# A change to a kernel

A Trainium2 kernel in Tile for eight cores. Each change is traced through the code before it is run; then its result is given, and at the end why.

## The inputs

From the reference program:

~~~python
D_MODEL = 2048
BATCH = 1
SEQ = 256
DEPTH = 1
CHUNK = 64
Q_BLOCK = 128
MIX_WIDTH = D_MODEL
EPS = 1e-6
MLA_HEADS = 8
MLA_Q_LORA = 512
MLA_KV_LORA = 256
MLA_NOPE = 128
MLA_ROPE = 64
MLA_V = 128
ROPE_BASE = 10000.0
SB_HEADS = 8
SB_DIM = 64
FOX_HEADS = 8
FOX_DIM = 64
IN_SIZES = (MLA_Q_LORA, MLA_KV_LORA, MLA_ROPE, 3 * SB_HEADS * SB_DIM, 3 * FOX_HEADS * FOX_DIM, FOX_HEADS)
IN_WIDTH = MLA_Q_LORA + MLA_KV_LORA + MLA_ROPE + 3 * SB_HEADS * SB_DIM + 3 * FOX_HEADS * FOX_DIM + FOX_HEADS
OUT_SIZES = (MLA_HEADS * MLA_V, SB_HEADS * SB_DIM, FOX_HEADS * FOX_DIM)
D_FF = 4 * D_MODEL
kernel_name = 'hybrid_mla_stickbreak_fox_block'
_drawn_inputs = setup_float32
def setup_float32(seed: int = 0) -> dict:
    key = jax.random.key(0)
    ks = jax.random.split(key, 20)
    n = jax.random.normal
    f32 = jnp.float32
    L, D = DEPTH, D_MODEL
    return {
        'x': n(ks[0], (BATCH, SEQ, D), f32),
        'c': n(ks[1], (BATCH, D), f32),
        'w_ada': n(ks[2], (L, D, 6 * D), f32) * (0.5 * D ** -0.5),
        'b_ada': n(ks[3], (L, 6 * D), f32) * 0.01,
        'norm_mix': 1.0 + 0.02 * n(ks[4], (L, D), f32),
        'w_in': n(ks[5], (L, D, IN_WIDTH), f32) * D ** -0.5,
        'q_norm': 1.0 + 0.02 * n(ks[6], (L, MLA_Q_LORA), f32),
        'w_uq': n(ks[7], (L, MLA_Q_LORA, MLA_HEADS * (MLA_NOPE + MLA_ROPE)), f32) * MLA_Q_LORA ** -0.5,
        'kv_norm': 1.0 + 0.02 * n(ks[8], (L, MLA_KV_LORA), f32),
        'w_ukv': n(ks[9], (L, MLA_KV_LORA, MLA_HEADS * (MLA_NOPE + MLA_V)), f32) * MLA_KV_LORA ** -0.5,
        'b_forget': 0.1 * n(ks[10], (L, FOX_HEADS), f32),
        'out_norm': 1.0 + 0.02 * n(ks[11], (L, MIX_WIDTH), f32),
        'w_out': n(ks[12], (L, MIX_WIDTH, D), f32) * MIX_WIDTH ** -0.5,
        'norm_ffn': 1.0 + 0.02 * n(ks[13], (L, D), f32),
        'w_ff1': n(ks[14], (L, D, D_FF), f32) * D ** -0.5,
        'w_ff2': n(ks[15], (L, D_FF, D), f32) * D_FF ** -0.5,
        'final_norm': 1.0 + 0.02 * n(ks[16], (D,), f32),
    }
def setup_float32(seed=0):
    import zlib
    import numpy as np
    out = dict(_drawn_inputs(seed))
    spreads = {}
    factors = {'b_ada': 2.997,
     'norm_mix': 8.0,
     'q_norm': 8.0,
     'kv_norm': 8.0,
     'b_forget': 8.0,
     'out_norm': 21.845,
     'norm_ffn': 16.76,
     'final_norm': 24.563}
    for name, (base, spread) in spreads.items():
        noise = np.random.default_rng([zlib.crc32(name.encode()), seed]).standard_normal(out[name].shape)
        drawn = base * np.exp(spread * noise) if base else spread * noise
        out[name] = __import__('jax').numpy.asarray(drawn.astype(out[name].dtype))
    for name, factor in factors.items():
        out[name] = (out[name] * factor).astype(out[name].dtype)
    return out
def setup_inputs():
    return {k: jnp.asarray(v).astype(jnp.bfloat16) for k, v in setup_float32(0).items()}
~~~

## The kernel

This version passes the check below.

~~~python
from contextlib import ExitStack
import numpy as np
import concourse.bass as bass
import concourse.tile as tile
from concourse import mybir
CORES = ("core_a", "core_b", "hbm")
BF = mybir.dt.bfloat16
F16 = mybir.dt.float16
F32 = mybir.dt.float32
ACT = mybir.ActivationFunctionType
OP = mybir.AluOpType
AX = mybir.AxisListType
ET = mybir.EngineType
EPS = 1e-6
NEG = -1e30
def input_shard_spec():
    return {
        "w_uq": (None, None, CORES),
        "w_ukv": (None, None, CORES),
        "w_out": (None, None, CORES),
        "norm_mix": (None, CORES),
        "norm_ffn": (None, CORES),
        "w_ff1": (None, None, CORES),
        "w_ff2": (None, CORES, None),
        "final_norm": (CORES,),
        "b_forget": (None, CORES),
    }
def rope_table():
    pos = np.arange(256, dtype=np.float32)
    inv = np.float32(10000.0) ** (-np.arange(0, 64, 2, dtype=np.float32) / np.float32(64))
    ang = pos[:, None] * inv[None, :].astype(np.float32)
    c, s = np.cos(ang).T, np.sin(ang).T
    return np.concatenate([c, c, s, s], axis=0).astype(np.float16)
def gate_rows():
    m = np.zeros((8, 128), np.float16)
    m[np.arange(8), 120 + np.arange(8)] = 1.0
    return m
def kernel(tc: tile.TileContext, ins: dict, outs: list) -> None:
    nc = tc.nc
    out = outs[0]
    V, S, G, T = nc.vector, nc.scalar, nc.gpsimd, nc.tensor
    table = nc.inline_tensor(rope_table())
    gates = nc.inline_tensor(gate_rows())
    def mm(o, lhsT, rhs, start, stop):
        return T.matmul(o, lhsT, rhs, start=start, stop=stop, skip_group_check=True)
    with ExitStack() as late:
        late.enter_context(tc.manual_schedule(engines={ET.SP, ET.PE, ET.Activation, ET.DVE, ET.Pool}))
        sp = late.enter_context(tc.sbuf_pool(name="sb", bufs=1))
        pp = late.enter_context(tc.psum_pool(name="ps", bufs=4))
        def sb(shape, dt, name):
            return sp.tile(shape, dt, name=name, tag=name)
        early = tc.sbuf_pool(name="early", bufs=1)
        ep = early.__enter__()
        def eb(shape, dt, name, tag=None, bufs=1):
            return ep.tile(shape, dt, name=name, tag=tag or name, bufs=bufs)
        def acc(name, shape=(128, 512), dt=F32):
            return pp.tile(list(shape), dt, name=name, tag="acc")
        def tmp(name, shape=(128, 512), dt=F32):
            return pp.tile(list(shape), dt, name=name, tag="tmp")
        S.preload_act_table_set("natural_log_exp_and_others")
        cb = sb([128, 16], BF, "cb")
        S.dma_start(out=cb[:], in_=ins["c"][0].rearrange("(p k) -> p k", k=16))
        wukv = sb([128, 2, 256], BF, "wukv")
        S.dma_start(out=wukv[:], in_=ins["w_ukv"][0].rearrange("(k p) n -> p k n", p=128))
        vr = sb([14, 128], BF, "vr")
        pid = nc.sync.partition_id()
        pid_v = nc.vector.partition_id()
        pid_g = nc.gpsimd.partition_id()
        chain = []
        def after(d, i):
            tc.add_manual_dep(d.ins, i.ins.name,
                              mybir.DependencyInfo(mybir.DependencyClass.Sync, mybir.DependencyReason.DATA),
                              reason="keeps the DMA queues free for an exchange")
        def ld(o, i, depth=4, hold=None):
            d = nc.sync.dma_start(out=o, in_=i)
            if len(chain) >= depth:
                after(d, chain[-depth])
            if hold is not None:
                after(d, hold)
            chain.append(d)
            return d
        xo = sb([128, 2, 256], BF, "xo")
        nc.sync.dma_start(out=xo[:], in_=ins["x"][0].rearrange("(t p) n -> p t n", p=128)[:, :, bass.ds(pid * 256, 256)])
        wada = ins["w_ada"][0].rearrange("(p k) n -> p k n", k=16)
        def ada_tile(blk):
            return eb([128, 16, 256], BF, f"wa{blk}", tag="wa", bufs=4)
        def ada_load(blk, k0=0, k1=16, step=4, **kw):
            for k in range(k0, k1, step):
                ld(wa[blk][:, k:k + step, :], wada[:, k:k + step, bass.ds(pid * 256 + blk * 2048, 256)], **kw)
        wa = {b: ada_tile(b) for b in (1, 0)}
        pid_s = nc.scalar.partition_id()
        bada = ins["b_ada"][0].rearrange("(b n) -> b n", b=6)
        for j in range(2):
            S.dma_start(out=vr[2 + 6 * j:8 + 6 * j, :], in_=bada[:, bass.ds(pid_s * 256 + j * 128, 128)])
        S.dma_start(out=vr[0:2, :], in_=ins["norm_mix"][0].rearrange("(k p) -> k p", p=128))
        for k0, k1 in ((0, 8), (8, 13), (13, 16)):
            for b in (1, 0):
                ada_load(b, k0, k1, k1 - k0, depth=99)
        win = ins["w_in"][0].rearrange("(r j p) n -> p j r n", p=128, j=2)
        wm = eb([128, 2, 8, 128], BF, "wm")
        for j in range(2):
            ld(wm[:, j, :, :], win[:, j, :, bass.ds(pid * 128 + ((pid + 1) >> 3) * 2888, 128)], depth=99)
        w3 = eb([128, 2, 8, 384], BF, "w3")
        wuq = sb([128, 4, 256], BF, "wuq")
        gsel = sb([128, 1], F16, "gsel")
        vr2 = sb([4, 128], BF, "vr2")
        gr = sb([8, 128], BF, "gr")
        V.memset(gr[:], 1.0)
        bfg = sb([128, 1], BF, "bfg")
        cs = sb([128, 256], F16, "cs")
        wo = sb([128, 16, 256], BF, "wo")
        w1 = sb([128, 8, 2, 1024], BF, "w1")
        w1src = ins["w_ff1"][0].rearrange("(r j p) n -> p r j n", p=128, j=2)
        w2a = sb([128, 8, 1024], BF, "w2a")
        w2src = ins["w_ff2"][0].rearrange("(k p) n -> p k n", p=128)
        def w2_load(dst, n):
            for k in (0, 2, 4, 6):
                ld(dst[:, k:k + 2, (n % 2) * 512:(n % 2) * 512 + 512], w2src[:, k:k + 2, n * 512:(n + 1) * 512])
        def w3_load(j, hold):
            for r0 in (0, 4):
                ld(w3[:, j, r0:r0 + 4, :], win[:, j, r0:r0 + 4, bass.ds(pid * 384 + 832, 384)], hold=hold)
                hold = None
        def loads_attention(hold):
            ld(wuq[:, :, 0:192], ins["w_uq"][0].rearrange("(k p) n -> p k n", p=128), hold=hold)
            nc.sync.dma_start(out=cs[:], in_=table[:, :])
            wa[2] = ada_tile(2)
            ada_load(2, 0, 12)
        def wo_load(b, hold=None):
            if b:
                ld(wo[b * 64 - 64:b * 64, 8:16, :],
                   ins["w_out"][0, 512 + b * 512:1024 + b * 512, :].rearrange("(r p) n -> p r n", p=64), hold=hold)
                return
            for r0 in (0, 4):
                ld(wo[:, r0:r0 + 4, :], ins["w_out"][0, r0 * 128:r0 * 128 + 512, :].rearrange("(r p) n -> p r n", p=128))
        def loads_rest(hold):
            ada_load(2, 12, 16, hold=hold)
            wo_load(0)
            wa[4] = ada_tile(4)
            ada_load(4)
            wo_load(1)
            wo_load(2)
            wa[3] = ada_tile(3)
            ada_load(3)
        def w1_load(j, rs, hold=None):
            for r in rs:
                ld(w1[:, r, j, :], w1src[:, r, j, :], hold=hold)
                hold = None
        def loads_ffn(hold):
            w1_load(0, range(5, 8), hold)
            w1_load(1, range(8))
            w2_load(w2a, 0)
            w2_load(w2a, 1)
        def select(t, pat, base, mul, op, f):
            G.affine_select(out=t, in_=t, pattern=pat, compare_op=op, fill=f, base=base, channel_multiplier=mul)
        def const(shape, dt, name, fill, sel=()):
            t = sb(shape, dt, name)
            G.memset(t[:], fill)
            for a in sel:
                select(t[:], *a)
            return t
        a2s = sb([128, 8, 256], F16, "a2s")
        V.memset(a2s[:], 0.0)
        eps = sb([128, 1], F32, "eps")
        V.memset(eps[:], EPS)
        one1 = sb([128, 1], F32, "one1")
        V.memset(one1[:], 1.0)
        ones = sb([128, 128], BF, "ones")
        V.memset(ones[:], 1.0)
        ident = const([128, 128], BF, "ident", 1.0, [([[-1, 128]], 0, 1, OP.is_equal, 0.0)])
        ident16 = sb([128, 128], F16, "ident16")
        V.tensor_copy(ident16[:], ident[:])
        ssx_all = sb([128, 8, 2], F32, "ssx_all")
        h_all = [sb([128, 8, 256], F16, f"h_all{j}") for j in range(2)]
        pg = sb([128, 8, 256], F16, "pg")
        ssp_all = sb([8, 256], F32, "ssp_all")
        a2r = sb([128, 8, 256], F16, "a2r")
        ob_all = sb([128, 8, 256], BF, "ob_all")
        oa_all = sb([128, 8, 256], BF, "oa_all")
        ss_all = sb([8, 256], F32, "ss_all")
        rs_all = [sb([128, 8, 256], BF, f"rs_all{h}") for h in range(2)]
        ss3_all = [sb([128, 8, 1], F32, f"ss3_all{h}") for h in range(2)]
        yfin = [sb([128, 8, 258], BF, f"yfin{h}") for h in range(2)]
        y_all = [t[:, :, 0:257] for t in yfin]
        fin = [t[:, :, 0:256] for t in yfin]
        shared = [ssx_all, *h_all, pg, ssp_all, a2r, ob_all, oa_all, ss_all, *rs_all, *ss3_all, *yfin]
        with tc.collective(replica_groups=[list(range(8))], sems=17, shared_outs=[t[:] for t in shared]) as cc:
            sems = list(cc.sems)
            def send(dst, src, repeat=None, rearrange=None):
                sem = sems.pop(0)
                inc = cc.remote_dma_broadcast_einops(dst, src, remote_sem=sem, repeat=repeat, rearrange=rearrange)
                cc.wait_inc(sem, inc, acquire=[dst])
            GATHER = "R p f -> S p R f"
            SCATTER = "R p S f -> S p R f"
            ssx = sb([128, 2], F32, "ssx")
            for t in range(2):
                xj = sb([128, 256], BF, f"xj{t}")
                V.scalar_tensor_tensor(out=xj[:], in0=xo[:, t, :], scalar=1.0, in1=xo[:, t, :], op0=OP.mult, op1=OP.mult,
                                       accum_out=ssx[:, t:t + 1])
            send(ssx_all[:], ssx[:], repeat=GATHER)
            identf = const([128, 128], F32, "identf", 1.0, [([[-1, 128]], 0, 1, OP.is_equal, 0.0)])
            nones = const([128, 128], BF, "nones", -1.0)
            mcaus = const([128, 128], BF, "mcaus", 0.0, [([[-1, 128]], 0, 1, OP.is_ge, NEG)])
            mchunk = const([128, 128], BF, "mchunk", 0.0)
            G.memset(mchunk[0:64, 64:128], NEG)
            mstrict = const([128, 128], BF, "mstrict", 0.0, [([[1, 128]], 0, -1, OP.is_gt, NEG)])
            nrev = const([128, 128], BF, "nrev", -1.0, [([[-1, 128]], 0, 1, OP.is_ge, 0.0)])
            ptri = sb([128, 256], F16, "ptri")
            G.memset(ptri[:], 1.0)
            select(ptri[:, 0:128], [[1, 128]], 0, -1, OP.is_ge, 0.0)
            ce = sb([128, 16], F32, "ce")
            S.activation(ce[:], cb[:], ACT.Exp, scale=-1.0)
            V.tensor_scalar_add(ce[:], ce[:], 1.0)
            V.reciprocal(ce[:], ce[:])
            ca = sb([128, 16], F16, "ca")
            V.tensor_mul(ca[:], ce[:], cb[:])
            mps = acc("mps")
            def mod_steps(k0, k1):
                for k in range(k0, k1):
                    for j in range(4):
                        mm(mps[:, j:j + 1], wa[1 - j // 2][:, k, (j % 2) * 128:(j % 2) * 128 + 128], ca[:, k:k + 1],
                           k == 0 and j == 0, k == 15)
            mod_steps(0, 8)
            rx = sb([128, 2], F32, "rx")
            V.reduce_sum(rx[:], ssx_all[:].rearrange("p r t -> p t r"), axis=AX.X)
            S.activation(rx[:], rx[:], ACT.Ln, scale=1.0 / 2048, bias=eps[:])
            S.activation(rx[:], rx[:], ACT.Exp, scale=-0.5)
            S.dma_start(out=gr[0:4, :], in_=ins["q_norm"][0].rearrange("(k p) -> k p", p=128))
            S.dma_start(out=gr[4:6, :], in_=ins["kv_norm"][0].rearrange("(k p) -> k p", p=128))
            S.dma_start(out=vr2[2:4, :], in_=ins["norm_ffn"][0].rearrange("(k p) -> k p", p=128))
            S.dma_start(out=bfg[:], in_=ins["b_forget"][:, :].to_broadcast([128, 1]))
            S.dma_start(out=gsel[:], in_=gates[bass.ds(pid_s, 1), :].rearrange("o p -> p o"))
            onorm = ins["out_norm"]
            S.dma_start(out=vr2[0:1, :], in_=onorm[:, bass.ds(pid_s * 128, 128)])
            S.dma_start(out=vr2[1:2, :].rearrange("o (a n) -> o a n", a=2),
                        in_=onorm[:, 1024:2048].rearrange("o (a n) -> o a n", a=2)[:, :, bass.ds(pid_s * 64, 64)])
            xs = sb([128, 2, 256], F16, "xs")
            for t in range(2):
                V.tensor_scalar(xs[:, t, :], xo[:, t, :], rx[:, t:t + 1], None, op0=OP.mult)
            xsp = tmp("xsp", (128, 1024), F16)
            for j in range(2):
                for t in range(2):
                    T.transpose(xsp[:, j * 256 + t * 128:j * 256 + (t + 1) * 128], xs[:, t, j * 128:(j + 1) * 128], ident16[:])
            xsT = sb([128, 2, 256], F16, "xsT")
            V.tensor_copy(xsT[:], xsp[:, 0:512].rearrange("p (j n) -> p j n", j=2))
            vtp = tmp("vtp", (128, 1024), BF)
            T.transpose(vtp[:, 0:14], vr[:], ident[0:14, 0:14])
            vc = sb([128, 14], F32, "vc")
            V.tensor_copy(vc[:], vtp[:, 0:14])
            def bcol(b):
                return vc[:, 2 + b:14:6]
            madd = sb([128, 4], F32, "madd")
            V.tensor_scalar(madd[:, 0:2], bcol(1), 1.0, None, op0=OP.add)
            V.tensor_copy(madd[:, 2:4], bcol(0))
            mmul = sb([128, 4], F32, "mmul")
            V.memset(mmul[:, 2:4], 1.0 / 64)
            V.tensor_scalar(mmul[:, 0:2], vc[:, 0:2], 1.0 / 64, None, op0=OP.mult)
            mod_steps(8, 16)
            modc = sb([128, 4], F32, "modc")
            V.tensor_add(modc[:], mps[:, 0:4], madd[:])
            V.tensor_mul(modc[:], modc[:], mmul[:])
            for j in range(2):
                ho = sb([128, 256], F16, f"ho{j}")
                last = V.tensor_scalar(ho[:], xsT[:, j, :], modc[:, j:j + 1], modc[:, 2 + j:3 + j], op0=OP.mult, op1=OP.add)
                send(h_all[j][:], ho[:], repeat=GATHER)
            rot = const([64, 128], BF, "rot", 0.0, [([[-1, 128]], 0, 1, OP.not_equal, 1.0),
                                                   ([[-1, 128]], 96, 1, OP.not_equal, 1.0)])
            select(rot[:, 64:128], [[-1, 64]], -32, 1, OP.not_equal, -1.0)
            twice = const([128, 128], BF, "twice", 0.0)
            for base in (0, 64, -64):
                select(twice[:], [[-1, 128]], base, 1, OP.not_equal, 1.0)
            fold = const([128, 64], BF, "fold", 0.0)
            for base in (0, 64):
                select(fold[:], [[-1, 64]], -base, 1, OP.not_equal, 1.0)
            blk = const([128, 128], BF, "blk", 0.0)
            G.memset(blk[0:64, 0:64], 1.0)
            G.memset(blk[64:128, 64:128], 1.0)
            ones8 = const([8, 128], F32, "ones8", 1.0)
            fones = const([128, 128], BF, "fones", 1.0)
            G.memset(fones[:, 0:64], 0.0)
            epsb = const([128, 1], F32, "epsb", EPS)
            G.memset(epsb[64:128, :], 0.0)
            tsel = sb([8, 130], F32, "tsel")
            G.memset(tsel[:], 0.0)
            G.memset(tsel[0:4, 0:1], 0.5)
            G.memset(tsel[0:6, 1:130], 1.0)
            G.memset(tsel[0:4, 1:130], 0.0)
            vb = const([128, 4, 128], BF, "vb", 0.0)
            w3_load(0, last)
            w3_load(1, None)
            warm = tmp("warm")
            for i in range(15):
                mm(warm[:, 0:256], ident16[:], a2s[:, 0, :], i == 0, i == 14)
            vtg = tmp("vtg", (128, 1024), BF)
            T.transpose(vtg[:, 0:8], gr[:], ident[0:8, 0:8])
            gc = sb([128, 8], F32, "gc")
            V.tensor_copy(gc[:], vtg[:, 0:8])
            gown = sb([128, 1], F32, "gown")
            V.tensor_copy(gown[:], gc[:, bass.ds(pid_v, 1)])
            xop = tmp("xop", (128, 1024), BF)
            for j in range(2):
                for t in range(2):
                    T.transpose(xop[:, j * 256 + t * 128:j * 256 + (t + 1) * 128], xo[:, t, j * 128:(j + 1) * 128], ident[:])
            xoT = sb([128, 2, 256], F32, "xoT")
            V.tensor_copy(xoT[:], xop[:, 0:512].rearrange("p (j n) -> p j n", j=2))
            nbf = sb([128, 1], F32, "nbf")
            V.tensor_scalar(nbf[:], bfg[:], -1.0, None, op0=OP.mult)
            KS = [(j, r) for j in range(2) for r in range(8)]
            pm = acc("pm")
            for k, (j, r) in enumerate(KS):
                mm(pm[:, 0:256], wm[:, j, r, :], h_all[j][:, r, :], k == 0, k == 15)
            pmb = sb([128, 256], F16, "pmb")
            last = V.tensor_scalar(pmb[:], pm[:, 0:256], gown[:], None, op0=OP.mult)
            send(pg[:], pmb[:], repeat=GATHER)
            loads_attention(last)
            sqp = sb([128, 256], BF, "sqp")
            S.square(sqp[:], pm[:, 0:256])
            p3 = [acc(f"p3{i}") for i in range(3)]
            p3.append(tmp("p3b"))
            def p3_step(k, i):
                j, r = KS[k]
                if i < 2:
                    mm(p3[i][:, 0:256], w3[:, j, r, i * 128:(i + 1) * 128], h_all[j][:, r, :], k == 0, k == 15)
                    return
                for t in range(2):
                    mm(p3[2 + t][:, 0:128], w3[:, j, r, 256:384], h_all[j][:, r, t * 128:(t + 1) * 128], k == 0, k == 15)
            vc2 = sb([128, 4], F32, "vc2")
            for k in range(12):
                if k == 2:
                    vtp2 = tmp("vtp2", (128, 1024), BF)
                    T.transpose(vtp2[:, 0:4], vr2[:], ident[0:4, 0:4])
                    V.tensor_copy(vc2[:], vtp2[:, 0:4])
                    sst = tmp("sst")
                    mm(sst[0:1, 0:256], ones[:, 0:1], sqp[:], True, True)
                    sso = sb([1, 256], F32, "sso")
                    S.copy(sso[:], sst[0:1, 0:256])
                    send(ssp_all[:], sso[:], repeat="R p f -> S (R p) f")
                for i in range(3):
                    p3_step(k, i)
            for i in range(3):
                for k in range(12, 16):
                    p3_step(k, i)
            G.tensor_scalar(wuq[:, :, 192:224], wuq[:, :, 160:192], -1.0, None, op0=OP.mult)
            G.tensor_copy(wuq[:, :, 224:256], wuq[:, :, 128:160])
            def put(eng, pid_e, i, half):
                rows = slice(64 * half, 64 * half + 64)
                dst = a2s[rows, bass.ds((pid_e * 6 + 2 * i + half) & 7, 1), :]
                return (V.tensor_copy if eng is V else S.copy)(dst, p3[i][rows, 0:256].unsqueeze(1))
            v0, v1 = put(V, pid_v, 0, 0), put(V, pid_v, 0, 1)
            s0, s1 = put(S, pid_s, 1, 0), put(S, pid_s, 1, 1)
            def put2(eng, pid_e, t, half):
                rows = slice(64 * half, 64 * half + 64)
                dst = a2s[rows, bass.ds((pid_e * 6 + 4 + half) & 7, 1), t * 128:(t + 1) * 128]
                return (V.tensor_copy if eng is V else S.copy)(dst, p3[2 + t][rows, 0:128].unsqueeze(1))
            v2, v3_ = put2(V, pid_v, 0, 0), put2(V, pid_v, 0, 1)
            s2, s3_ = put2(S, pid_s, 1, 0), put2(S, pid_s, 1, 1)
            by = ((v0, 0, 0), (v1, 1, 0), (s0, 0, 1), (s1, 1, 1), (v2, 0, 2), (v3_, 1, 2), (s2, 0, 3), (s3_, 1, 3))
            for n, (a, h, x) in enumerate(by):
                for b, g, y in by[:n]:
                    if h == g and (a.ins.engine != b.ins.engine):
                        tc.declare_no_dep(a.ins, b.ins, reason="six different slots")
            last = s2
            send(a2r[:], a2s[:], rearrange=SCATTER)
            loads_rest(last)
            TILES = ((0, 128), (128, 256))
            st = tmp("st")
            gt = acc("gt")
            rp = tmp("rp")
            kps = acc("kps")
            qps = acc("qps")
            vps = acc("vps")
            z = tmp("z")
            fs = tmp("fs")
            for t in range(2):
                mm(gt[:, t:t + 1], pg[:, 7, t * 128:(t + 1) * 128], gsel[:], t == 0, True)
            mm(gt[:, 256:512], rot[:], pg[0:64, 6, :], False, True)
            mm(st[:, 256:512], tsel[:, 2:130], ssp_all[:], True, True)
            for k in range(4):
                mm(rp[:, 0:256], wuq[:, k, 128:256], pg[:, k, :], k == 0, k == 3)
            fx = sb([128, 2], F32, "fx")
            V.tensor_scalar(fx[:], gt[:, 0:2], -64.0, nbf[:], op0=OP.mult, op1=OP.add)
            fa = sb([128, 2], F32, "fa")
            S.activation(fa[:], fx[:], ACT.Abs)
            S.activation(fa[:], fa[:], ACT.Exp, scale=-1.0)
            S.activation(fa[:], fa[:], ACT.Ln, bias=one1[:])
            rq = sb([128, 256], F16, "rq")
            rk = sb([128, 256], F16, "rk")
            V.tensor_mul(rk[:], gt[:, 256:512], cs[:])
            mm(kps[:, 256:512], twice[:], rk[:], True, True)
            for t in range(2):
                mm(st[:, 2 * t:2 * t + 2], ssp_all[:, t * 128:(t + 1) * 128], tsel[:, 0:2], False, True)
            for k in range(2):
                mm(kps[:, 0:256], wukv[:, k, 0:128], pg[:, 4 + k, :], False, k == 1)
            for t in range(2):
                for k in range(2):
                    mm(vps[:, t * 128:(t + 1) * 128], pg[:, 4 + k, t * 128:(t + 1) * 128], wukv[:, k, 128:256], k == 0 and t == 0, k == 1)
            for t in range(2):
                mm(z[:, 256 * t:256 * t + 128], ident[:], mstrict[:], t == 0, False)
            for k in range(4):
                mm(qps[:, 0:256], wuq[:, k, 0:128], pg[:, k, :], k == 0, k == 3)
            V.tensor_mul(rq[:], rp[:, 0:256], cs[:])
            rkb = sb([128, 256], F32, "rkb")
            S.activation(rkb[:], st[:, 256:512], ACT.Ln, scale=4096.0 / 256, bias=eps[:])
            S.activation(rkb[:], rkb[:], ACT.Exp, scale=-0.5)
            rc = sb([128, 4], F32, "rc")
            S.activation(rc[:], st[:, 0:4], ACT.Ln, scale=4096.0 / 256, bias=eps[:])
            S.activation(rc[:], rc[:], ACT.Exp, scale=-0.5)
            lf = sb([128, 2], F32, "lf")
            V.scalar_tensor_tensor(out=lf[:], in0=fx[:], scalar=0.0, in1=fa[:], op0=OP.max, op1=OP.add)
            lfh = sb([128, 2, 2], F16, "lfh")
            V.tensor_copy(lfh[:, 0, :], lf[:])
            rkk = sb([128, 256], F16, "rkk")
            V.tensor_copy(rkk[:], kps[:, 256:512])
            V.tensor_sub(lfh[:, 1, :], lf[:], lfh[:, 0, :])
            knT = sb([128, 256], F16, "knT")
            V.tensor_mul(knT[:], kps[:, 0:256], rkb[:])
            qnT = sb([128, 256], F16, "qnT")
            S.copy(qnT[:], qps[:, 0:256])
            def got(t, p):
                e = ((p + 2) >> 3, (p >> 2) + 1, (((p + 6) >> 3) & 1) + 2)[t % 3]
                return a2r[:, bass.ds(e + 4 * (t // 3), 1), :].squeeze(1)
            q3 = [sb([128, 256], F16, f"q3{i}") for i in range(2)]
            k3 = [sb([128, 256], F16, f"k3{i}") for i in range(2)]
            v3 = [sb([128, 256], F16, f"v3{i}") for i in range(2)]
            V.tensor_scalar(k3[0][:], got(1, pid_v), 32.0, None, op0=OP.mult)
            V.tensor_scalar(q3[0][:], got(0, pid_v), 16.0, None, op0=OP.mult)
            V.tensor_scalar(k3[1][:], got(4, pid_v), 32.0, None, op0=OP.mult)
            V.tensor_scalar(q3[1][:], got(3, pid_v), 16.0, None, op0=OP.mult)
            for i in range(2):
                G.tensor_copy(v3[i][:], got(3 * i + 2, pid_g))
            qsc = sb([128, 2], F32, "qsc")
            V.tensor_scalar(qsc[:], rc[:, 0:4:2], float(4096 * 192.0 ** -0.5), None, op0=OP.mult)
            vsc = sb([128, 4], F32, "vsc")
            V.tensor_scalar(vsc[:], rc[:], 64.0, None, op0=OP.mult)
            vm = sb([128, 2, 128], BF, "vm")
            for t in range(2):
                V.tensor_scalar(vm[:, t, :], vps[:, t * 128:(t + 1) * 128], vsc[:, 2 * t + 1:2 * t + 2], None, op0=OP.mult)
            mm(z[:, 0:256], k3[0][:, 0:128], q3[0][:], False, False)
            mm(z[:, 256:384], k3[0][:, 128:256], q3[0][:, 128:256], False, False)
            ms_ = tmp("msc")
            for t, (lo, n) in enumerate(TILES):
                qs = slice(t * 128, (t + 1) * 128)
                mm(ms_[:, lo + n - 128:lo + n], ident[:], mchunk[:], t == 0, False)
                mm(ms_[:, lo:lo + n], rq[:, qs], rkk[:, 0:n], False, False)
                mm(ms_[:, lo:lo + n], qnT[:, qs], knT[:, 0:n], False, True)
            for t, (lo, n) in enumerate(TILES):
                mm(fs[:, lo + n - 128:lo + n], ident[:], mcaus[:], t == 0, False)
            for i in range(2):
                f0, f1 = (lfh[:, i, t:t + 1].to_broadcast([128, 128]) for t in range(2))
                mm(fs[:, 0:128], f0, ptri[:, 0:128], False, False)
                mm(fs[:, 128:384], f0, ptri[:], False, False)
                mm(fs[:, 256:384], f1, ptri[:, 0:128], False, False)
            for t, (lo, n) in enumerate(TILES):
                mm(fs[:, lo:lo + n], q3[1][:, t * 128:(t + 1) * 128], k3[1][:, 0:n], False, True)
            vtok = acc("vtok", (128, 8, 64))
            for i in range(2):
                for t in range(2):
                    mm(vtok[:, 2 * i + t, :], v3[i][:, t * 128:(t + 1) * 128], fold[:], i + t == 0, True)
            def sm_max(sc, scale, name):
                mx = sb([128, 2], F32, name + "mx")
                for t, (lo, n) in enumerate(TILES):
                    V.reduce_max(mx[:, t:t + 1], sc[:, lo:lo + n], axis=AX.X)
                if scale is None:
                    V.tensor_scalar(mx[:], mx[:], -1.0, None, op0=OP.mult)
                else:
                    V.scalar_tensor_tensor(out=mx[:], in0=mx[:], scalar=-1.0, in1=scale[:], op0=OP.mult, op1=OP.mult)
                return mx
            def sm_exp(sc, mx, scale, name):
                pb = sb([128, 384], BF, name + "pb")
                for t, (lo, n) in enumerate(TILES):
                    S.activation(pb[:, lo:lo + n], sc[:, lo:lo + n], ACT.Exp, bias=mx[:, t:t + 1],
                                 scale=1.0 if scale is None else scale[:, t:t + 1])
                return pb
            def sm_t(pb, name):
                pt = tmp(name + "pt", (128, 1024), BF)
                for i in range(3):
                    T.transpose(pt[:, i * 128:(i + 1) * 128], pb[:, i * 128:(i + 1) * 128], ident[:])
                pT = sb([128, 384], BF, name + "pT")
                V.tensor_copy(pT[:], pt[:, 0:384])
                return pT
            last_op = [None]
            def weigh(o, v, w, first, final):
                mm(o[:, 0:256], v(0), w[:, 0:256], first, False)
                mm(o[:, 128:256], v(1), w[:, 256:384], False, final)
            def head_stat(o, l, onesm, name):
                so = sb([128, 256], BF, name + "so")
                S.square(so[:], o[:, 0:256])
                l2 = sb([128, 256], BF, name + "l2")
                rl = sb([128, 256], BF, name + "rl")
                V.tensor_scalar(rl[:], l[:, 0:256], EPS ** 0.5, None, op0=OP.mult)
                V.tensor_mul(l2[:], rl[:], rl[:])
                mm(o[:, 256:512], onesm[:], l2[:], False, False)
                mm(o[:, 256:512], onesm[:], so[:], False, True)
            def head_norm(o, n, gcol, name, **kw):
                rn = sb([128, 256], F32, name + "rn")
                S.activation(rn[:], o[:, 256:512], ACT.Ln, scale=1.0 / n, **kw)
                S.activation(rn[:], rn[:], ACT.Exp, scale=-0.5)
                oT = sb([128, 256], BF, name + "oT")
                last_op[0] = V.scalar_tensor_tensor(out=oT[:], in0=o[:, 0:256], scalar=gcol, in1=rn[:], op0=OP.mult, op1=OP.mult)
                return oT
            ze = sb([128, 384], F32, "ze")
            S.activation(ze[:], z[:, 0:384], ACT.Abs)
            S.activation(ze[:], ze[:], ACT.Exp, scale=-1.0)
            S.activation(ze[:], ze[:], ACT.Ln, bias=one1[:])
            mmx = sm_max(ms_, qsc, "m")
            mpb = sm_exp(ms_, mmx, qsc, "m")
            fmx = sm_max(fs, None, "f")
            fpb = sm_exp(fs, fmx, None, "f")
            spb = sb([128, 384], BF, "spb")
            V.scalar_tensor_tensor(out=spb[:], in0=z[:, 0:384], scalar=0.0, in1=ze[:], op0=OP.max, op1=OP.add)
            mp2 = acc("mp2")
            def mod_cols(lo, w):
                for i in range(2):
                    for k in range(16):
                        mm(mp2[:, lo + i:lo + i + 1], w[:, k, i * 128:i * 128 + 128], ca[:, k:k + 1], False, k == 15)
            def busy(n):
                for _ in range(n):
                    mm(mp2[:, 256:512], ident16[:], a2s[:, 0, :], False, True)
            mm(mp2[:, 256:512], ident16[:], a2s[:, 0, :], True, True)
            busy(5)
            mpT = sm_t(mpb, "m")
            mm(z[:, 0:384], nrev[:], spb[:], False, False)
            mm(z[:, 128:256], nones[:], spb[:, 256:384], False, True)
            for i in range(2):
                V.tensor_scalar(vb[:, 2 * i:2 * i + 2, i * 64:i * 64 + 64], vtok[:, 2 * i:2 * i + 2, :], 64.0, None, op0=OP.mult)
            fpT = sm_t(fpb, "f")
            ab = sb([128, 384], BF, "ab")
            S.activation(ab[:], z[:, 0:384], ACT.Exp)
            oa = acc("oa")
            ob = acc("ob")
            msums = tmp("msums")
            fsums = acc("fsums")
            weigh(oa, lambda t: vm[:, t, :], mpT, True, True)
            weigh(msums, lambda t: ones[:], mpT, True, True)
            busy(2)
            weigh(ob, lambda t: vb[:, t, :], ab, True, False)
            weigh(fsums, lambda t: fones[:], fpT, True, True)
            weigh(ob, lambda t: vb[:, 2 + t, :], fpT, False, True)
            head_stat(oa, msums, ones, "m")
            busy(2)
            head_stat(ob, fsums, blk, "b")
            oaT = head_norm(oa, 128, vc2[:, 0:1], "m")
            send(oa_all[:], oaT[:], repeat=GATHER)
            obT = head_norm(ob, 64, vc2[:, 1:2], "b", bias=epsb[:])
            send(ob_all[:], obT[:], repeat=GATHER)
            mod_cols(0, wa[2])
            mod_cols(2, wa[4])
            mod_cols(4, wa[3])
            busy(8)
            w1_load(0, range(5), hold=last_op[0])
            ga = sb([128, 2], F32, "ga")
            V.tensor_add(ga[:], mp2[:, 0:2], bcol(2))
            am = sb([128, 2], F32, "am")
            V.scalar_tensor_tensor(out=am[:], in0=mp2[:, 2:4], scalar=1.0, in1=bcol(4), op0=OP.add, op1=OP.add)
            V.tensor_mul(am[:], am[:], vc2[:, 2:4])
            gaa = sb([128, 2], F32, "gaa")
            V.tensor_mul(gaa[:], ga[:], am[:])
            yj = [sb([128, 257], BF, f"yj{j}") for j in range(2)]
            xoa = sb([128, 2, 256], F32, "xoa")
            for j in range(2):
                V.tensor_scalar(xoa[:, j, :], xoT[:, j, :], am[:, j:j + 1], None, op0=OP.mult)
            for j in range(2):
                V.tensor_add(yj[j][:, 256:257], mp2[:, 4 + j:5 + j], bcol(3)[:, j:j + 1])
            xp = [acc(f"xp{j}") for j in range(2)]
            for j in range(2):
                for r in range(8):
                    mm(xp[j][:, 0:256], wo[:, r, j * 128:(j + 1) * 128], oa_all[:, r, :], r == 0, False)
            x2T = sb([128, 2, 256], F32, "x2T")
            sq2 = sb([128, 2, 256], BF, "sq2")
            for j in range(2):
                for r in range(8):
                    mm(xp[j][:, 0:256], wo[:, 8 + r, j * 128:(j + 1) * 128], ob_all[:, r, :], False, r == 7)
                last = V.scalar_tensor_tensor(out=yj[j][:, 0:256], in0=xp[j][:, 0:256], scalar=gaa[:, j:j + 1],
                                              in1=xoa[:, j, :], op0=OP.mult, op1=OP.add)
                send(y_all[j], yj[j][:], repeat=GATHER)
            loads_ffn(last)
            for j in range(2):
                V.scalar_tensor_tensor(out=x2T[:, j, :], in0=xp[j][:, 0:256], scalar=ga[:, j:j + 1], in1=xoT[:, j, :],
                                       op0=OP.mult, op1=OP.add)
                S.square(sq2[:, j, :], x2T[:, j, :])
            early.__exit__(None, None, None)
            lp = late.enter_context(tc.sbuf_pool(name="late", bufs=1, reuse_waits="tile"))
            cur = [16448 + 8192]
            def lb(shape, dt, name, off=None):
                if off is None:
                    off = cur[0]
                    cur[0] += (int(np.prod(shape[1:])) * (4 if dt == F32 else 2) + 63) // 64 * 64
                return lp.tile(shape, dt, name=name, tag=name, offset=off)
            w2b = lb([128, 8, 1024], BF, "w2b", 0)
            wa[5] = lb([128, 16, 256], BF, "wa5", 16448)
            w2_load(w2b, 2)
            w2_load(w2b, 3)
            fnb = lb([128, 256], BF, "fnb")
            ld(fnb[:], ins["final_norm"][:].unsqueeze(0).to_broadcast([128, 256]))
            ada_load(5, 0, 8)
            ada_load(5, 8, 16)
            x3 = [lb([128, 256], F32, f"x3{h}") for h in range(2)]
            yf = [lb([128, 256], BF, f"yf{h}") for h in range(2)]
            j3 = [lb([128, 256], BF, f"j3{h}") for h in range(2)]
            uT = lb([128, 8, 256], BF, "uT")
            x2 = lb([128, 2, 256], F32, "x2")
            part = [lb([128, 8, 256], BF, f"part{h}") for h in range(2)]
            up = [(acc if f < 4 else tmp)(f"up{f}") for f in range(8)]
            def ff1(j, rs, fs_):
                for r in rs:
                    for f in fs_:
                        mm(up[f][:, 0:257], w1[:, r, j, f * 128:(f + 1) * 128], y_all[j][:, r, :], j + r == 0, (j, r) == (1, 7))
            F = range(8)
            ff1(0, range(3), F)
            ssr = sb([1, 256], F32, "ssr")
            for t in range(2):
                cols = slice(t * 128, (t + 1) * 128)
                for j in range(2):
                    mm(up[6 + t][0:1, 257:385], ones[:, 0:1], sq2[:, j, cols], False, j == 1)
                V.tensor_copy(ssr[:, cols], up[6 + t][0:1, 257:385])
            send(ss_all[:], ssr[:], repeat="R p f -> S (R p) f")
            for t in range(2):
                for j in range(2):
                    u = up[2 * t + j][:, 257:385]
                    mm(u, x2T[:, j, t * 128:(t + 1) * 128], identf[:], False, True)
                    V.tensor_copy(x2[:, t, j * 128:(j + 1) * 128], u)
            ff1(0, range(3, 8), F)
            rfb = sb([128, 2, 128], F32, "rfb")
            for i in range(2):
                mm(up[4 + i][:, 257:385], ones8[:], ss_all[:, i * 128:(i + 1) * 128], False, True)
            for i in range(2):
                S.activation(rfb[:, i, :], up[4 + i][:, 257:385], ACT.Ln, scale=1.0 / 2048, bias=eps[:])
            S.activation(rfb[:], rfb[:], ACT.Exp, scale=-0.5)
            rfb = rfb[:].rearrange("p i n -> p (i n)")
            ff1(1, range(4), F)
            bf = sb([128, 8], F32, "bf")
            uts = {}
            uts_ = [lb([128, 256], F32, f"ut{i}") for i in range(6)]
            for f in range(9):
                if f < 8:
                    ff1(1, range(4, 8), [f])
                    ut = uts_[f % 3]
                    V.tensor_mul(ut[:], up[f][:, 0:256], rfb)
                    V.tensor_copy(bf[:, f:f + 1], up[f][:, 256:257])
                    ur = uts_[3 + f % 3]
                    S.activation(ur[:], ut[:], ACT.Relu, bias=bf[:, f:f + 1])
                    uts[f] = ur
                if f > 0:
                    (V if f % 2 == 0 else G).tensor_mul(uT[:, f - 1, :], uts[f - 1][:], uts[f - 1][:])
            gmb = sb([128, 256], F32, "gmb")
            banks = [acc, tmp]
            def ff2_block(h, n, split=False):
                w, c = (w2a, w2b)[n // 2], (n % 2) * 512
                if not split:
                    fp = acc(f"fp{h}{n}")
                    for k in range(8):
                        mm(fp[:], uT[:, k, h * 128:(h + 1) * 128], w[:, k, c:c + 512], k == 0, k == 7)
                    src = fp[:].rearrange("p (s n) -> p s n", s=2)
                    V.tensor_copy(part[h][:, 2 * n:2 * n + 1, :], src[:, 0:1, :])
                    S.copy(part[h][:, 2 * n + 1:2 * n + 2, :], src[:, 1:2, :])
                    return
                for i in range(2):
                    fp = banks[i](f"fp{h}{n}{i}")
                    for k in range(8):
                        mm(fp[:, 0:256], uT[:, k, h * 128:(h + 1) * 128], w[:, k, c + i * 256:c + i * 256 + 256], k == 0, k == 7)
                    if i:
                        V.tensor_copy(part[h][:, 2 * n + i, :], fp[:, 0:256])
                    else:
                        S.copy(part[h][:, 2 * n + i, :], fp[:, 0:256])
            for h, n in ((0, 0), (1, 0), (0, 1), (1, 1), (0, 2), (0, 3)):
                ff2_block(h, n)
            send(rs_all[0][:], part[0][:], rearrange=SCATTER)
            ff2_block(1, 2)
            ff2_block(1, 3, True)
            send(rs_all[1][:], part[1][:], rearrange=SCATTER)
            gmp = tmp("gmp")
            for i in range(2):
                for k in range(16):
                    mm(gmp[:, i:i + 1], wa[5][:, k, i * 128:i * 128 + 128], ca[:, k:k + 1], i + k == 0, k == 15)
            gmc = sb([128, 2], F32, "gmc")
            V.tensor_add(gmc[:], gmp[:, 0:2], bcol(5))
            gmd = sb([128, 2, 128], F16, "gmd")
            for i in range(2):
                V.tensor_scalar(gmd[:, i, :], ident16[:], gmc[:, i:i + 1], None, op0=OP.mult)
            ss3 = [sb([128, 1], F32, f"ss3{h}") for h in range(2)]
            for h in range(2):
                rd = acc(f"rd{h}")
                for r in range(8):
                    mm(rd[:, 0:256], ident[:], rs_all[h][:, r, :], r == 0, r == 7)
                if h == 0:
                    mm(gmp[:, 256:512], ones[:], gmd[:].rearrange("p i n -> p (i n)"), False, True)
                    S.copy(gmb[:], gmp[:, 256:512])
                V.tensor_mul(x3[h][:], rd[:, 0:256], gmb[:])
                V.tensor_add(x3[h][:], x3[h][:], x2[:, h, :])
                S.activation(j3[h][:], x3[h][:], ACT.Square, accum_out=ss3[h][:])
                V.tensor_mul(yf[h][:], x3[h][:], fnb[:])
                send(ss3_all[h][:], ss3[h][:], repeat=GATHER)
                send(fin[h], yf[h][:], repeat=GATHER)
            def s3_of(h):
                s3 = sb([128, 1], F32, f"s3{h}")
                V.reduce_sum(s3[:], ss3_all[h][:], axis=AX.XY)
                S.activation(s3[:], s3[:], ACT.Ln, scale=1.0 / 2048, bias=eps[:])
                S.activation(s3[:], s3[:], ACT.Exp, scale=-0.5)
                return s3
            s3 = [s3_of(0)]
            for h in range(2):
                for i in range(4):
                    V.tensor_scalar(part[h][:, 2 * i:2 * i + 2, :], fin[h][:, 2 * i:2 * i + 2, :], s3[h][:], None, op0=OP.mult)
                    (nc.sync if i % 2 else S).dma_start(
                        out=out[0, h * 128:(h + 1) * 128, i * 512:(i + 1) * 512],
                        in_=part[h][:, 2 * i:2 * i + 2, :].rearrange("p r n -> p (r n)"))
                    if h == 0 and i == 1:
                        s3.append(s3_of(1))
~~~

## The check

Each version is built for the chip and then run in the instruction-level simulator with its race detector on. The run must end, and the outputs must be finite and agree with the reference within bounds. A version can fail by a data race, a semaphore race, a deadlock, NaN or inf, wrong values, a read of memory that it has not written, or a refusal by the build. The simulator fills memory that was never written with NaN and refuses most reads of bytes that still belong to an earlier tile. Tile gives a tile its slot at its first write; tiles of one tag take their slots in the order in which the code first writes them, while other ready work may be reordered; a deadlock over slots is found when the kernel is built.

## Change 1, to the kernel above

~~~diff
--- before.py
+++ after.py
@@ -140,13 +140,13 @@
             wo_load(1)
             wo_load(2)
             wa[3] = ada_tile(3)
-            ada_load(3)
+            ada_load(3, 0, 8)
         def w1_load(j, rs, hold=None):
             for r in rs:
                 ld(w1[:, r, j, :], w1src[:, r, j, :], hold=hold)
                 hold = None
         def loads_ffn(hold):
-            w1_load(0, range(5, 8), hold)
+            w1_load(0, range(2, 8), hold)
             w1_load(1, range(8))
             w2_load(w2a, 0)
             w2_load(w2a, 1)
@@ -385,14 +385,11 @@
             rq = sb([128, 256], F16, "rq")
             rk = sb([128, 256], F16, "rk")
             V.tensor_mul(rk[:], gt[:, 256:512], cs[:])
-            mm(kps[:, 256:512], twice[:], rk[:], True, True)
-            for t in range(2):
-                mm(st[:, 2 * t:2 * t + 2], ssp_all[:, t * 128:(t + 1) * 128], tsel[:, 0:2], False, True)
+            mm(rp[:, 256:512], twice[:], rk[:], False, True)
+            for t in range(2):
+                mm(gt[:, 8 + 2 * t:10 + 2 * t], ssp_all[:, t * 128:(t + 1) * 128], tsel[:, 0:2], False, True)
             for k in range(2):
-                mm(kps[:, 0:256], wukv[:, k, 0:128], pg[:, 4 + k, :], False, k == 1)
-            for t in range(2):
-                for k in range(2):
-                    mm(vps[:, t * 128:(t + 1) * 128], pg[:, 4 + k, t * 128:(t + 1) * 128], wukv[:, k, 128:256], k == 0 and t == 0, k == 1)
+                mm(kps[:, 0:256], wukv[:, k, 0:128], pg[:, 4 + k, :], k == 0, k == 1)
             for t in range(2):
                 mm(z[:, 256 * t:256 * t + 128], ident[:], mstrict[:], t == 0, False)
             for k in range(4):
@@ -402,14 +399,14 @@
             S.activation(rkb[:], st[:, 256:512], ACT.Ln, scale=4096.0 / 256, bias=eps[:])
             S.activation(rkb[:], rkb[:], ACT.Exp, scale=-0.5)
             rc = sb([128, 4], F32, "rc")
-            S.activation(rc[:], st[:, 0:4], ACT.Ln, scale=4096.0 / 256, bias=eps[:])
+            S.activation(rc[:], gt[:, 8:12], ACT.Ln, scale=4096.0 / 256, bias=eps[:])
             S.activation(rc[:], rc[:], ACT.Exp, scale=-0.5)
+            rkk = sb([128, 256], F16, "rkk")
+            V.tensor_copy(rkk[:], rp[:, 256:512])
             lf = sb([128, 2], F32, "lf")
             V.scalar_tensor_tensor(out=lf[:], in0=fx[:], scalar=0.0, in1=fa[:], op0=OP.max, op1=OP.add)
             lfh = sb([128, 2, 2], F16, "lfh")
             V.tensor_copy(lfh[:, 0, :], lf[:])
-            rkk = sb([128, 256], F16, "rkk")
-            V.tensor_copy(rkk[:], kps[:, 256:512])
             V.tensor_sub(lfh[:, 1, :], lf[:], lfh[:, 0, :])
             knT = sb([128, 256], F16, "knT")
             V.tensor_mul(knT[:], kps[:, 0:256], rkb[:])
@@ -442,6 +439,9 @@
                 mm(ms_[:, lo + n - 128:lo + n], ident[:], mchunk[:], t == 0, False)
                 mm(ms_[:, lo:lo + n], rq[:, qs], rkk[:, 0:n], False, False)
                 mm(ms_[:, lo:lo + n], qnT[:, qs], knT[:, 0:n], False, True)
+            for t in range(2):
+                for k in range(2):
+                    mm(vps[:, t * 128:(t + 1) * 128], pg[:, 4 + k, t * 128:(t + 1) * 128], wukv[:, k, 128:256], k == 0 and t == 0, k == 1)
             for t, (lo, n) in enumerate(TILES):
                 mm(fs[:, lo + n - 128:lo + n], ident[:], mcaus[:], t == 0, False)
             for i in range(2):
@@ -503,28 +503,27 @@
             S.activation(ze[:], ze[:], ACT.Ln, bias=one1[:])
             mmx = sm_max(ms_, qsc, "m")
             mpb = sm_exp(ms_, mmx, qsc, "m")
-            fmx = sm_max(fs, None, "f")
-            fpb = sm_exp(fs, fmx, None, "f")
             spb = sb([128, 384], BF, "spb")
             V.scalar_tensor_tensor(out=spb[:], in0=z[:, 0:384], scalar=0.0, in1=ze[:], op0=OP.max, op1=OP.add)
+            fmx = sm_max(fs, None, "f")
             mp2 = acc("mp2")
-            def mod_cols(lo, w):
+            def mod_cols(lo, w, mp2=mp2, k0=0, k1=16):
                 for i in range(2):
-                    for k in range(16):
+                    for k in range(k0, k1):
                         mm(mp2[:, lo + i:lo + i + 1], w[:, k, i * 128:i * 128 + 128], ca[:, k:k + 1], False, k == 15)
-            def busy(n):
-                for _ in range(n):
-                    mm(mp2[:, 256:512], ident16[:], a2s[:, 0, :], False, True)
-            mm(mp2[:, 256:512], ident16[:], a2s[:, 0, :], True, True)
-            busy(5)
+            def busy(n, mp2=mp2, start=False):
+                for i in range(n):
+                    mm(mp2[:, 256:512], ident16[:], a2s[:, 0, :], start and i == 0, True)
+            busy(6, start=True)
             mpT = sm_t(mpb, "m")
             mm(z[:, 0:384], nrev[:], spb[:], False, False)
             mm(z[:, 128:256], nones[:], spb[:, 256:384], False, True)
+            ab = sb([128, 384], BF, "ab")
+            S.activation(ab[:], z[:, 0:384], ACT.Exp)
+            fpb = sm_exp(fs, fmx, None, "f")
             for i in range(2):
                 V.tensor_scalar(vb[:, 2 * i:2 * i + 2, i * 64:i * 64 + 64], vtok[:, 2 * i:2 * i + 2, :], 64.0, None, op0=OP.mult)
             fpT = sm_t(fpb, "f")
-            ab = sb([128, 384], BF, "ab")
-            S.activation(ab[:], z[:, 0:384], ACT.Exp)
             oa = acc("oa")
             ob = acc("ob")
             msums = tmp("msums")
@@ -544,9 +543,11 @@
             send(ob_all[:], obT[:], repeat=GATHER)
             mod_cols(0, wa[2])
             mod_cols(2, wa[4])
-            mod_cols(4, wa[3])
-            busy(8)
-            w1_load(0, range(5), hold=last_op[0])
+            mp4 = tmp("mp4")
+            busy(12, mp4, True)
+            mod_cols(0, wa[3], mp4, 0, 8)
+            ada_load(3, 8, 16, hold=last_op[0])
+            w1_load(0, range(2))
             ga = sb([128, 2], F32, "ga")
             V.tensor_add(ga[:], mp2[:, 0:2], bcol(2))
             am = sb([128, 2], F32, "am")
@@ -558,8 +559,6 @@
             xoa = sb([128, 2, 256], F32, "xoa")
             for j in range(2):
                 V.tensor_scalar(xoa[:, j, :], xoT[:, j, :], am[:, j:j + 1], None, op0=OP.mult)
-            for j in range(2):
-                V.tensor_add(yj[j][:, 256:257], mp2[:, 4 + j:5 + j], bcol(3)[:, j:j + 1])
             xp = [acc(f"xp{j}") for j in range(2)]
             for j in range(2):
                 for r in range(8):
@@ -567,11 +566,17 @@
             x2T = sb([128, 2, 256], F32, "x2T")
             sq2 = sb([128, 2, 256], BF, "sq2")
             for j in range(2):
+                if j == 1:
+                    mod_cols(0, wa[3], mp4, 8, 16)
+                    for i in range(2):
+                        V.tensor_add(yj[i][:, 256:257], mp4[:, i:i + 1], bcol(3)[:, i:i + 1])
+                    send(y_all[0], yj[0][:], repeat=GATHER)
                 for r in range(8):
                     mm(xp[j][:, 0:256], wo[:, 8 + r, j * 128:(j + 1) * 128], ob_all[:, r, :], False, r == 7)
                 last = V.scalar_tensor_tensor(out=yj[j][:, 0:256], in0=xp[j][:, 0:256], scalar=gaa[:, j:j + 1],
                                               in1=xoa[:, j, :], op0=OP.mult, op1=OP.add)
-                send(y_all[j], yj[j][:], repeat=GATHER)
+                if j == 1:
+                    send(y_all[1], yj[1][:], repeat=GATHER)
             loads_ffn(last)
             for j in range(2):
                 V.scalar_tensor_tensor(out=x2T[:, j, :], in0=xp[j][:, 0:256], scalar=ga[:, j:j + 1], in1=xoT[:, j, :],
~~~

### Trace

1. Hunks in the diff's order.
 - `ada_load(3, 0, 8)` and `w1_load(0, range(2, 8), hold)` alter which slices of `wa[3]` and `w1` load at which point.
 - The `twice` product moves from `kps[:, 256:512]` to `rp[:, 256:512]`. The `rc` statistics move from `st[:, 0:4]` to `gt[:, 8:12]`. `kps[:, 0:256]` now starts its own group. The four `vps` matmuls are removed here.
 - `rc` reads `gt[:, 8:12]`, and `rkk` reads `rp[:, 256:512]` and moves up.
 - The four `vps` matmuls are added after the `ms_` loop.
 - `fpb` moves after `ab`; `mod_cols` takes an `mp2` argument and a K range, `busy` an `mp2` argument and `start`.
 - A new tile `mp4`, tag "tmp", takes the `wa[3]` columns; `w1_load(0, range(2))` and the second half of `wa[3]` load late.
 - The `yj[:, 256:257]` writes and the send of `y_all[0]` move into the `j == 1` trip.

2. First hunk, loads. `ada_load(3, 0, 8)` issues k = 0 and 4. The later `ada_load(3, 8, 16, hold=last_op[0])` issues k = 8 and 12, so all 16 rows arrive. For `w1[:, r, 0, :]`, rows 2 to 7 come from `loads_ffn` and rows 0 and 1 from `w1_load(0, range(2))`, which makes eight. The first user, `ff1(0, range(3), F)`, comes after both in the text, so each row has its writer. The hold refers to the DVE write of `obT`, which is issued earlier and does not depend on these loads.

3. `rp` bank. The group `rp[:, 0:256]` opens with `k == 0` as its start, which clears the bits of the whole bank. `mm(rp[:, 256:512], twice[:], rk[:], False, True)` then meets clear bits in columns 256 to 511. The skill's PSUM page says that a matmul without `first_mm` overwrites where the bit is clear. The `rp` K loop precedes it on the PE, so no later start wipes it. Result: `rk` doubled, as before.

4. `gt` bank. `mm(gt[:, 0:1], ..., t == 0, True)` clears the bank. Column 1, then columns 256 to 511, then columns 8 to 9 and 10 to 11 follow with start False, all on disjoint columns. Each of the last two is a single matmul with K = 8 on 128 output partitions. `rc` takes `gt[:, 8:12]`, four columns into `[128, 4]`. The shapes agree.

5. `kps` now opens with `k == 0` at `kps[:, 0:256]`, then accumulates k = 1. `knT` reads only columns 0 to 255, and `rkk` no longer reads this bank. No stale column is read. `st` keeps the `[256:512]` write with start True and a read of the same columns.

6. `vps`: who writes it before its first read? The tile is created by `vps = acc("vps")`, which only names it. Its only writers are the four matmuls `mm(vps[:, t * 128:(t + 1) * 128], pg[:, 4 + k, ...], ...)`. They now stand after the loop that ends with `mm(ms_[:, lo:lo + n], qnT[:, qs], knT[:, 0:n], False, True)`.

7. The reader is `V.tensor_scalar(vm[:, t, :], vps[:, t * 128:(t + 1) * 128], vsc[:, 2 * t + 1:2 * t + 2], ...)`. It stands after `vsc` and before `mm(z[:, 0:256], k3[0][:, 0:128], ...)`, which itself comes before `ms_ = tmp("msc")`. Does a hunk move it? The hunk headers `-402,14 +399,14` and `-442,6 +439,9` both carry an offset of -3, so nothing between old line 416 and line 441 was altered. The `vm` loop lies in that stretch. The reader stayed and the writer moved below it.

8. Run by hand: trip t = 0 reads `vps[:, 0:128]` with zero writes recorded on the tile, and t = 1 reads `vps[:, 128:256]` likewise. Dependencies are tracked from program order, so the later matmul gets a write-after-read edge on `vm`, and `vm` gets no read-after-write edge on any matmul. Could scheduling save it? DVE is listed in `manual_schedule`, and in any case no edge would make `vm` follow the matmuls. Tile gives the slot at the first write, so at the read `vps` owns no bank at all. Whatever bank is assumed holds either NaN or the bytes of an earlier "acc" tile such as `p3` slot contents. This is a read of unwritten or foreign memory, on every schedule.

9. Remaining "acc" slots up to `xp1`, in first-write order: `gt`, `kps`, `qps`, `vps`, `vtok`, `mp2`, `oa`, `ob`, `fsums`, `xp0`, `xp1`. `vtok` needs `gt` done (`rc` and `rk` read it earlier). `mp2` needs `kps` done (`knT`). `oa` needs `qps` done. Each last read precedes the successor's first write in the text, so no slot cycle appears apart from the question of `vps`.

10. "tmp" order: `st`, `rp`, `z`, `msc`, `fs`, `mpt`, `fpt`, `msums`, `mp4`. `z`'s last reader `ab` now comes before `sm_t(fpb, "f")`. `fs`'s last reader is `fpb`, also earlier than the first write of `mp4`. `up4` to `up7` come after `mp4`'s last read in the `j == 1` trip. No cycle.

11. `mp4` accumulation. `busy(12, mp4, True)` has start True only at i = 0, on columns 256 to 511. Columns 0 and 1 then overwrite at k = 0 and add for k = 1 to 15, in two halves. No start lies between k = 7 and k = 8, so the sum survives. The `mp2` group likewise starts once, in `busy(6, start=True)`.

12. `yj[0]`: columns 0 to 255 are written in trip j = 0, column 256 at the head of trip j = 1, then the send. `yj[1]` gets column 256 at the same place and columns 0 to 255 before its send. Send order and the count of 17 semaphores are unchanged.

13. Weighing. The one fault found is `vm` reading `vps` before any instruction writes it, certain on every schedule and met before anything later in the kernel. The page's category for it is a read of never-written memory. A builder complaint about a tile without a slot, or NaN, is a less likely label for the same event. The forecast is failure by a read of unwritten memory at the `vm` loop.

Verdict before the run: it reads memory that it has not written, or goes out of bounds (chance of passing: 3 in 100).

### Result

The version read memory that it had not written, or went out of bounds.

~~~text
concourse.bass_interp.WorkerFailure: Worker process crashed during simulation: 1 (exit code 1), 2 (exit code 1), 3 (exit code 1), 4 (exit code 1), 5 (exit code 1), 6 (exit code 1), 7 (exit code 1), 8 (exit code 1)
Worker 1 raised RuntimeError: Attempt to read data for psum tensor vps_544 (id: 19) accessed memory that's potentially conflicting with
- p32_438 (line 57, id: 10)
(The other workers' errors are in this exception's `raised`, and on stderr.)
~~~

## Trying a fix

Step 8 found this fault. `vps_544` is the tile that `vm` reads before its first matmul; `p32_438` is the earlier "acc" tile whose bytes are still there. The numbers 19 and 10 are their ids. The `vm` loop has to follow the moved `vps` matmuls.

~~~diff
--- before.py
+++ after.py
@@ -430,6 +430,4 @@
             V.tensor_scalar(vsc[:], rc[:], 64.0, None, op0=OP.mult)
             vm = sb([128, 2, 128], BF, "vm")
-            for t in range(2):
-                V.tensor_scalar(vm[:, t, :], vps[:, t * 128:(t + 1) * 128], vsc[:, 2 * t + 1:2 * t + 2], None, op0=OP.mult)
             mm(z[:, 0:256], k3[0][:, 0:128], q3[0][:], False, False)
             mm(z[:, 256:384], k3[0][:, 128:256], q3[0][:, 128:256], False, False)
@@ -443,4 +441,6 @@
                 for k in range(2):
                     mm(vps[:, t * 128:(t + 1) * 128], pg[:, 4 + k, t * 128:(t + 1) * 128], wukv[:, k, 128:256], k == 0 and t == 0, k == 1)
+            for t in range(2):
+                V.tensor_scalar(vm[:, t, :], vps[:, t * 128:(t + 1) * 128], vsc[:, 2 * t + 1:2 * t + 2], None, op0=OP.mult)
             for t, (lo, n) in enumerate(TILES):
                 mm(fs[:, lo + n - 128:lo + n], ident[:], mcaus[:], t == 0, False)
~~~

Both `vm` reads now follow all four `vps` matmuls and still precede `weigh(oa, ...)`. No PE instruction ahead of those matmuls needs `vm`, so the new DVE wait closes no cycle, and the `vps` slot is free before `ob`. No tile or byte is added. The remaining risk is a second fault in the moved loads, the `mp4` slot or the later `y_all[0]` send, which the early crash would have hidden. Chance of passing: 88 in 100.

The patched version passed the check.

The pass confirms that putting the `vm` loop below the four `vps` matmuls removes the refused read; the patched version was not run on a chip. It cures the fault and keeps the late `vps` matmuls. On DVE, `vm` now waits behind the `ms_` work on the PE, as does all DVE work written after it. The loop could also stand after the `fs` matmuls, anywhere before `weigh(oa, ...)`.

## Why change 1 failed

Tile takes dependencies from code order: a read written above a tile's first write gets no edge from that write. The stated check refuses most reads of bytes that still belong to an earlier tile. Before the change, the four `vps` matmuls stood above the `vm` loop.

A chip would compute wrong values (not run): `vm` would take old bank contents, and `oa` would be wrong.

The trace in hindsight. The forecast was right, by the right cause; steps 6 to 8 decided it. The result settles step 8's open choice of contents: the bytes belonged to one of the `p3` tiles it offered. Counted in first-write order with four slots for the tag, `vps` is the ninth "acc" tile and takes the slot of the fifth, that same `p3` tile.

Step 3 is false in "Result: `rk` doubled, as before": the three `select(twice[:], ...)` with bases 0, 64 and -64 put ones on the diagonal and 64 off it, so each output row is row p plus the row 64 away, the two halves of `rk` summed. That slip did not touch the verdict. The first-write orders of steps 9 and 10 and the 17 sends of step 12 hold, and the patched version showed no second fault.

To carry over. When a change moves the writes of a tile down past other work, find every read of that tile and check that each still stands, in code order, below the writes whose values it needs. A reader left above them gets no dependency on them and sees whatever its bytes held before.
